# A change to a kernel

A Trainium2 kernel in raw Bass. Each change is traced through the code before it is run; then its result is given, and at the end why.

## The inputs

From the reference program:

~~~python
D_MODEL = 1024
BATCH = 1
SEQ = 2048
DEPTH = 1
HEAD_DIM = 64
ATTN_GROUPS = ((128, 1), (512, 4), (2048, 16))
N_ATTN_GROUPS = len(ATTN_GROUPS)
HEADS_PER_GROUP = 8
N_ATTN_HEADS = N_ATTN_GROUPS * HEADS_PER_GROUP
ATTN_OUT_WIDTH = HEADS_PER_GROUP * HEAD_DIM
QKV_WIDTH = 3 * N_ATTN_HEADS * HEAD_DIM
BLOCK = 128
REL_BUCKETS = 32
REL_MAX_DIST = 2048
SSM_WIDTH = D_MODEL // 2
SSM_GROUP = 16
SSM_GROUPS = SSM_WIDTH // SSM_GROUP
SSM_STATE = 64
IN_WIDTH = QKV_WIDTH + SSM_WIDTH + 2 * D_MODEL
N_EXPERTS = 32
TOP_K = 4
D_FF = D_MODEL
SWIGLU_LIMIT = 7.0
SWIGLU_ALPHA = 1.702
EPS = 1e-6
kernel_name = "hybrid_dilated_attn_s5_moe_block"
~~~

The reference program's inputs, by name, type and shape:

~~~text
x: float32 [1, 2048, 1024]
g_mix: float32 [1, 1024]
w_in: float32 [1, 1024, 7168]
q_gain: float32 [1, 3, 64]
k_gain: float32 [1, 3, 64]
rel_bias: float32 [32, 24]
ssm_a_re: float32 [1, 32, 64]
ssm_a_im: float32 [1, 32, 64]
ssm_log_dt: float32 [1, 32]
ssm_b_re: float32 [1, 32, 64, 16]
ssm_b_im: float32 [1, 32, 64, 16]
ssm_c_re: float32 [1, 32, 16, 64]
ssm_c_im: float32 [1, 32, 16, 64]
ssm_d: float32 [1, 512]
w_glu: float32 [1, 512, 512]
b_glu: float32 [1, 512]
w_attn_proj: float32 [1, 512, 1024]
w_ssm_proj: float32 [1, 512, 1024]
w_out: float32 [1, 1024, 1024]
g_ffn: float32 [1, 1024]
w_router: float32 [1, 1024, 32]
b_router: float32 [1, 32]
w_gate_up: float32 [1, 32, 1024, 2048]
b_gate_up: float32 [1, 32, 2048]
w_down: float32 [1, 32, 1024, 1024]
b_down: float32 [1, 32, 1024]
~~~

## The kernel

This version passes the check below. Parts that the changes do not touch are left out, as marked.

~~~python
from contextlib import ExitStack
import numpy as np
import concourse.bass as bass
from concourse import mybir
ALU = mybir.AluOpType
ACT = mybir.ActivationFunctionType
AX = mybir.AxisListType
F32 = mybir.dt.float32
F32R = mybir.dt.float32r
I32 = mybir.dt.int32
U32 = mybir.dt.uint32
ds = bass.ds
P = 128
D = 1024
KD = D // P
S = 2048
NT = S // P
DH = 64
GROUPS = ((128, 1), (512, 4), (2048, 16))
HG = 8
AW = HG * DH
# ... lines 22 to 24 left out
CH = 512
NCH = S // CH
NBLK = CH // P
# ... lines 28 to 33 left out
PAIRS = SG // 2
# ... lines 35 to 40 left out
LARGE, MIDDLE, SMALL = 384, 320, 256
# ... lines 42 to 47 left out
class Tools:
# ... lines 49 to 56 left out
    def sem(self, name):
        self.taken.append(self.nc.alloc_semaphore(f"{self.tag}_{name}"))
        return self.taken[-1]
    def give_back(self):
        for sem in self.cleared:
            self.nc.release_semaphore(sem)
        Tools.used = Tools.used + self.taken
    def clear_used(self, pool):
        for sem in Tools.used:
            pool.sem_clear(sem)
        self.cleared, Tools.used = Tools.used, []
    def sems(self, names):
        return [self.sem(n) for n in names.split()]
class Steps:
    def __init__(self, eng, sem, base=0):
        self.eng, self.sem, self.base, self.n = eng, sem, base, 0
    def __call__(self, ins):
        self.n += 1
        ins.then_inc(self.sem, 1)
        self.eng.wait_ge(self.sem, self.base + self.n)
def stop_until(eng, sem, value, tick):
    eng.wait_ge(sem, value)
# ... lines 79 to 83 left out
        t_ = Tools(nc, ctx, "cst")
# ... lines 85 to 97 left out
def project(nc, x, g_row, w_in, ident, ssm, rel_bias, onehot, prm, rho, s5_d, rows_d, rep_d, u_d, qkv_d, gate_d,
            pads, fills):
    XR, RAW, RING, OR, OB = 3, 4, 9, 3, 6
# ... lines 101 to 107 left out
    BP = 4
# ... lines 109 to 120 left out
    with ExitStack() as ctx:
        t_ = Tools(nc, ctx, "prj")
        hh, hl = (t_.sb(n, [P, KD, S], F32R) for n in ("hh", "hl"))
        raw = [t_.sb(f"raw{r}", [P, AW]) for r in range(RAW)]
        wh, wl = (t_.sb(n, [P, RING, AW], F32R) for n in ("wh", "wl"))
        xt = [t_.sb(f"x{r}", [P, D]) for r in range(XR)]
        gb = t_.sb("gb", [P, D])
        sq = t_.sb("sq", [P, AW])
        ot = [t_.sb(f"o{r}", [P, AW]) for r in range(OR)]
# ... lines 130 to 133 left out
        hss, hms, hrms, hrstd = (t_.sb(n, [P, 2, HG]) for n in ("hss", "hms", "hrms", "hrstd"))
        pt = [t_.ps(f"t{h}") for h in range(2)]
# ... lines 136 to 141 stand in the diff
            "g_in ss_ready ms_ready rms_ready rstd_ready h_ready turned hh_ready hl_ready wh_ready wl_ready "
            "w_free mm o_ready summed sq_ready hss_ready hms_ready hrms_ready hrstd_ready")
        tab_out = [t_.sem(f"tab_out{z}") for z in range(2)]
# ... lines 145 to 148 left out
        cpad_out = [t_.sem(f"cpad_out{z}") for z in range(2)]
# ... lines 150 to 165 left out
        hot = [t[0:BUCKETS + 1, at:at + STEPS_W] for t, at in ((xt[0], 128), (xt[1], 0), (xt[1], 512))]
        rows = [t[0:HG, at:at + STEPS_W] for t, at in ((xt[2], 0), (xt[2], 512), (gb, 0))]
# ... lines 168 to 170 left out
        inm = [place(xt[2], 2 * W * z, 2, W) for z in range(2)]
        itmp = [place(gb, W * n, TS, SC) for n in range(2)]
# ... lines 173 to 178 stand in the diff
        def splits_at(m, t):
            if m + 1 == NM:
                return []
            first = (m + 1) * KD
            return [first] if t == 5 else list(range(first + 1, first + KD)) if t == NT - 1 else []
        with nc.Block() as block:
            @block.gpsimd
            def _(pool):
# ... lines 187 to 193 left out
                def output_map(p):
# ... lines 195 to 198 left out
                    flat = lambda t: t.rearrange("p j c -> p (j c)")
# ... lines 200 to 204 left out
                    pool.tensor_tensor(cpad[z][:, 1, :], flat(ctmp[0]), flat(ctmp[1]), ALU.add).then_inc(cpad_ready, 1)
                    pool.wait_ge(cpad_ready, p + 1)
                def input_map(p):
# ... lines 208 to 210 left out
                    flat = lambda t: t.rearrange("p j c -> p (j c)")
# ... lines 212 to 216 left out
                    pool.tensor_tensor(inm[z][:, 1, :], flat(itmp[0]), flat(itmp[1]), ALU.add).then_inc(inm_ready, 1)
# ... lines 218 to 224 left out
            def _(sp):
# ... lines 226 to 234 stand in the diff
                    sp.dma_start(xt[b % XR][:, :], x[b * P:(b + 1) * P, :]).then_inc(x_in[b % XR], 16)
                def store(n):
                    m, t = divmod(n, NT)
                    kind, _, where = mats[m]
                    sp.wait_ge(o_ready, n + 1)
                    if kind == GATE:
                        f, c = divmod(t, NCH)
                        dst = gate_d[:, where * (AW // P) + f, c * CH:(c + 1) * CH]
                    elif kind == U:
                        dst = u_d[t * P:(t + 1) * P, :]
                    else:
                        dst = qkv_d[where[0], t * P:(t + 1) * P, where[1], :]
                    sp.dma_start(dst, ot[n % OR][:, :]).then_inc(o_out[n % OR], 16)
# ... lines 248 to 272 left out
                def store_rows():
                    sp.wait_ge(rows_saved, NG)
# ... lines 275 to 285 stand in the diff
                    for t in range(NT):
# ... lines 287 to 289 left out
                        if n:
                            store(n - 1)
                        ahead = min(NS, (m + 1) * KD + RAW + (0 if t < 6 else 1))
# ... lines 293 to 329 left out
                for r in range(OR):
                    sp.wait_ge(o_out[r], 16 * len(range(r, NM * NT, OR)))
            @block.tensor
            def _(pe):
                def turn(b):
                    pe.wait_ge(h_ready, b + 1)
                    for h in range(2):
                        if b:
                            pe.wait_ge(hl_ready, 2 * (b - 1) + h + 1)
                        for k in range(4):
                            last = pe.transpose(pt[h][:, k * P:(k + 1) * P],
                                                xt[b % XR][:, (4 * h + k) * P:(4 * h + k + 1) * P], ident[:, :])
                        last.then_inc(turned, 1)
# ... lines 343 to 360 left out
                turn(0)
# ... lines 362 to 368 stand in the diff
                        if n >= OB:
# ... lines 370 to 375 stand in the diff
                                f, c = divmod(t, NCH)
                                cols, toks = slice(f * P, (f + 1) * P), slice(c * CH, (c + 1) * CH)
                                pairs = ((wh[:, s % RING, cols], hh[:, k, toks]), (wh[:, s % RING, cols], hl[:, k, toks]),
                                         (wl[:, s % RING, cols], hh[:, k, toks]))
                            else:
                                toks = slice(t * P, (t + 1) * P)
                                pairs = ((hh[:, k, toks], wh[:, s % RING, :]), (hh[:, k, toks], wl[:, s % RING, :]),
                                         (hl[:, k, toks], wh[:, s % RING, :]))
# ... lines 384 to 400 left out
            def _(act):
                act.dma_start(gb[:, :], on_rows(g_row, P)).then_inc(g_in, 16)
                def square(b):
                    act.wait_ge(x_in[b % XR], 16 * (b // XR) + 16)
                    if b >= 2:
                        act.wait_ge(ms_ready, b - 1)
                    for h in range(2):
                        if b or h:
                            act.wait_ge(ss_ready, 2 * b + h)
                        act.activation(sq[:, :], xt[b % XR][:, h * AW:(h + 1) * AW], ACT.Square,
                                       accum_out=ss[:, 2 * (b % 2) + h:2 * (b % 2) + h + 1]).then_inc(ss_ready, 1)
                def root(b):
                    act.wait_ge(ms_ready, b + 1)
                    act.activation(rms[:, b % 2:b % 2 + 1], ms[:, b % 2:b % 2 + 1], ACT.Sqrt).then_inc(rms_ready, 1)
                def high(b):
                    for h in range(2):
                        act.wait_ge(turned, 2 * b + h + 1)
# ... lines 418 to 431 stand in the diff
                    if kind == Q:
# ... lines 433 to 437 left out
                        act.activation(hrms[:, i % 2, :], hms[:, i % 2, :], ACT.Sqrt).then_inc(hrms_ready, 1)
# ... lines 439 to 457 stand in the diff
                        if n:
                            leave(n - 1)
                        for s in splits_at(m, t):
                            split(s)
# ... lines 462 to 467 left out
                leave(NM * NT - 1)
# ... lines 469 to 475 stand in the diff
                        dve.wait_ge(rms_ready, b - 1)
                    tt(ms[:, z], ss[:, 2 * (b % 2):2 * (b % 2) + 1], ss[:, 2 * (b % 2) + 1:2 * (b % 2) + 2],
# ... lines 478 to 483 stand in the diff
                    if b == 0:
                        dve.wait_ge(g_in, 16)
                    stt(xt[b % XR][:, :], xt[b % XR][:, :], rstd[:, z], gb[:, :], ALU.mult, ALU.mult).then_inc(h_ready, 1)
                def low(b):
                    for h in range(2):
                        part = (slice(None), slice(4 * h, 4 * h + 4), slice(b * P, (b + 1) * P))
                        dve.wait_ge(hh_ready, 2 * b + h + 1)
                        tt(hl[part], pt[h][:, :].rearrange("p (k n) -> p k n", k=4), hh[part].bitcast(F32),
# ... lines 492 to 498 stand in the diff
                        return
# ... lines 500 to 509 left out
                    if n >= OR:
                        dve.wait_ge(o_out[n % OR], 16 * (n // OR))
# ... lines 512 to 524 left out
                def square(re, im, a, b, t):
                    tt(t[0], a, a, ALU.mult)
                    tt(t[1], b, b, ALU.mult)
                    go(tt(t[2], a, b, ALU.mult))
                    tt(re, t[0], t[1], ALU.subtract)
                    go(tsc(im, t[2], 2.0, None, ALU.mult))
# ... lines 531 to 628 left out
                def save_pair(p):
# ... lines 630 to 639 left out
                    go_on(tt(skip, skip, dsk[:, p:p + 1].to_broadcast([2 * SC, SC]), ALU.mult))
                    tt(first_[:, 0:SC], first_[:, 0:SC], skip, ALU.add).then_inc(first_saved, 1)
# ... lines 642 to 655 stand in the diff
                            leave(n - 1)
                        if (m, t - 1) in pair_at:
                            save_pair(pair_at[m, t - 1])
                        for s in splits_at(m, t):
                            split(s)
# ... lines 661 to 672 left out
def s5(nc, u_d, ident, rho, s5_d, y_out):
    tab_d, cpad_d, inT_d, first_d = s5_d
    BP = 4
    NB = PAIRS // BP
# ... lines 677 to 679 left out
    with ExitStack() as ctx:
        t_ = Tools(nc, ctx, "s5")
# ... lines 682 to 698 left out
        tok_in = [t_.sem(f"tok_in{f}") for f in range(NB)]
        tab_in, map_in, cpad_in, f_in, y_stored = ([t_.sem(f"{n}{z}") for z in range(2)] for n in (
# ... lines 701 to 705 left out
        with nc.Block() as block:
            @block.sync
            def _(sp):
# ... lines 709 to 730 left out
                def store(b):
                    sp.wait_ge(o_saved, 4 * (b + 1))
                    sp.dma_start(y_out[:, b, :], yT[b % 2][:, :]).then_inc(y_stored[b % 2], 16)
# ... lines 734 to 739 left out
                load_outputs(1)
# ... lines 741 to 749 stand in the diff
            @block.gpsimd
# ... lines 751 to 837 left out
            def _(act):
                def save_inputs(p):
# ... lines 840 to 843 left out
                    act.activation(u8[b % 2][:, q, :, :, :].rearrange("p h k n -> p (h k) n"), ps_t[:, :, :],
                                   ACT.Copy).then_inc(u8_ready, 1)
                def save_states(b, n):
# ... lines 847 to 849 left out
                    act.activation(xs[:, 2 * n:2 * n + 2, :, :], ps_x[n][:, :, :, :], ACT.Copy).then_inc(x_saved, 1)
# ... lines 851 to 869 left out
            def _(dve):
                tt, stt = dve.tensor_tensor, dve.scalar_tensor_tensor
                go = Steps(dve, step_v)
                def scan(b):
# ... lines 874 to 889 left out
                    dve.tensor_tensor_scan(flat(z_out), flat(decay), flat(z_in), 0.0, ALU.mult, ALU.add).then_inc(scanned, 1)
# ... lines 891 to 905 left out
                def flat(t):
                    return t[:, :, :, :].rearrange("p r q n -> p (r q n)")
# ... lines 908 to 934 left out
def attention(nc, qkv_d, q_gain, k_gain, rep_d, ident, pieces, spare, att_d):
    NB, PR = 6, 3
# ... lines 937 to 943 left out
    with ExitStack() as ctx:
        t_ = Tools(nc, ctx, "att")
# ... lines 946 to 956 left out
        raw = [t_.sb(f"raw{r}", [P, 2 * AW]) for r in range(PR)]
# ... lines 958 to 961 left out
        blk_in = [t_.sem(f"blk_in{r}") for r in range(NB)]
        ao_out = [t_.sem(f"ao_out{z}") for z in range(AO)]
        raw_in = [t_.sem(f"raw_in{r}") for r in range(PR)]
        bias_in = [t_.sem(f"bias_in{g}") for g in range(len(GROUPS))]
        (gain_in, gain_ready, high, low, zeros, q_turned, q_ready, k_turned, k_ready, k_kept, s_mm, s_read, p_ready, t_mm, pt_ready, pv_mm,
         o_saved) = t_.sems("gain_in gain_ready high low zeros q_turned q_ready k_turned k_ready k_kept s_mm s_read p_ready t_mm "
# ... lines 968 to 973 left out
        with nc.Block() as block:
            @block.sync
            def _(sp):
# ... lines 977 to 979 left out
                def load(n):
                    g, row, step, _ = blocks[n]
                    if n >= NB:
                        sp.wait_ge(pv_mm, PB * (n - NB + 2))
                    sp.dma_start(blk[n % NB][:, :, :], qkv_d[g, row:row + (P - 1) * step + 1:step, :, :]).then_inc(
# ... lines 985 to 996 left out
                for n in range(NBL):
                    if n + NB - 1 < NBL:
                        load(n + NB - 1)
                    if n % 2 == 0 and n // 2 < len(pieces):
                        r = n // 2
                        if r >= PR:
                            sp.wait_ge(low, r - PR + 1)
                        sp.dma_start(raw[r % PR][:, :], pieces[r][0]).then_inc(raw_in[r % PR], 16)
# ... lines 1005 to 1011 left out
            def _(pool):
# ... lines 1013 to 1015 left out
                for n in range(NBL):
# ... lines 1017 to 1021 left out
                    if n % 2 and n // 2 < len(pieces):
                        r = n // 2
                        _, h, l = pieces[r]
                        pool.wait_ge(raw_in[r % PR], 16 * (r // PR) + 16)
                        pool.tensor_copy(h, raw[r % PR][:, :]).then_inc(high, 1)
                        pool.wait_ge(high, r + 1)
                        pool.tensor_tensor(l, raw[r % PR][:, :], h.bitcast(F32), ALU.subtract).then_inc(low, 1)
            @block.tensor
            def _(pe):
                def turn_q(n):
                    pe.wait_ge(blk_in[n % NB], 16 * (n // NB) + 16)
# ... lines 1033 to 1093 left out
            def _(act):
                act.wait_ge(zeros, 2)
                def save_q(n):
                    act.wait_ge(q_turned, n + 1)
                    for e in range(2):
                        rows = slice(DH * e, DH * e + DH)
                        act.activation(qz[n % 2][rows, e:HG:2, :], qk[rows, :, :], ACT.Copy).then_inc(q_ready, 1)
# ... lines 1101 to 1110 left out
                def save_o(n):
                    act.wait_ge(pv_mm, PB * (n + 1))
                    act.activation(ao[n % AO][:, :, 0:DH], ob[n % 2][:, :].rearrange("p (h d) -> p h d", h=HG),
                                   ACT.Copy).then_inc(o_saved, 1)
# ... lines 1115 to 1163 left out
                        save_p(step - 2)
def mix(nc, ident, yT_d, att_d, gate_d, weights, b_glu, w_out, spare, mixed_d):
# ... lines 1166 to 1172 stand in the diff
        ring = [t_.sb(f"ring{r}", [P, 2, CH]) for r in range(GR)]
        gh, gl, wsh, wsl, wah, wal = weights
        bg = t_.sb("bg", [P, KA])
        a_at, c_at, m_at = KA * CH, KA * CH + 2 * NG * HG * RW, KA * CH + 2 * NG * HG * RW + 2 * AW
        y = spare[:, 0:a_at].rearrange("p (k n) -> p k n", k=KA)
        yh, yl, ah, al = ([t_.sb(f"{n}{z}", [P, KA, CH], F32R) for z in range(2)] for n in ("yh", "yl", "ah", "al"))
# ... lines 1179 to 1183 left out
        low, den, rden = ([t_.sb(f"{n}{z}", [P, HG]) for z in range(2)] for n in ("low", "den", "rden"))
# ... lines 1185 to 1189 left out
        ring_in = [t_.sem(f"ring_in{r}") for r in range(GR)]
        a_in = [t_.sem(f"a_in{z}") for z in range(2)]
        mx_out = [t_.sem(f"mx_out{r}") for r in range(MR)]
        (bg_in, y_in, yh_ready, yl_ready, glu_mm, sig, gated, y2h_ready, y2l_ready, step, added,
# ... lines 1194 to 1201 stand in the diff
                def load_gates(t):
                    c, o = divmod(t, NO)
                    r = t % GR
                    if t >= GR:
                        sp.wait_ge(weighed_a, t - GR + 1)
                        sp.wait_ge(weighed_b, t - GR + 1)
# ... lines 1208 to 1214 stand in the diff
                        sp.wait_ge(combined, n - 1)
                    for g in range(NG):
                        sp.dma_start(a[n % 2][g][:, :, :].rearrange("p h w -> p (h w)"),
                                     att_d[g, n * P:(n + 1) * P, :]).then_inc(a_in[n % 2], 16)
                def store(t):
                    c, o = divmod(t, NO)
                    sp.wait_ge(mx_ready, t + 1)
                    sp.dma_start(mixed_d[:, o, c * CH:(c + 1) * CH], mx[t % MR][:, :]).then_inc(mx_out[t % MR], 16)
                load_y(0)
# ... lines 1224 to 1248 stand in the diff
                    sp.wait_ge(mx_out[r], 16 * len(range(r, NCH * NO, MR)))
            @block.tensor
            def _(pe):
                def turn(n):
                    pe.wait_ge(combined, n + 1)
                    if n >= 2:
                        pe.wait_ge(al_ready, n - 1)
# ... lines 1256 to 1268 stand in the diff
                        last.then_inc(glu_mm, 1)
                def product(c, o, j):
                    z, t = c % 2, c * NO + o
# ... lines 1272 to 1281 stand in the diff
                    last.then_inc(mm, 1)
                glu(0, range(KA // 2))
                turn(0)
                glu(0, range(KA // 2, KA))
                turn(1)
                product(0, 0, 0)
                product(0, 1, 0)
                turn(2)
                turn(3)
                for c in range(NCH):
                    more = c + 1 < NCH
# ... lines 1293 to 1318 stand in the diff
                        act.wait_ge(combined, n - 1)
                    act.activation(wgt[n % 2][:, :, :], dif[n % 2][:, :, :], ACT.Exp).then_inc(w_ready, 1)
                def save(n):
                    act.wait_ge(turned, n + 1)
                    act.activation(ah[n // NBLK % 2][:, :, n % NBLK * P:(n % NBLK + 1) * P], pt[n % 2][:, :, :],
                                   ACT.Copy).then_inc(ah_ready, 1)
                split_y(0)
# ... lines 1326 to 1331 left out
                sigmoid(0, 2)
                sigmoid(0, 3)
                split_gated(0)
                save(1)
                weigh(2)
                weigh(3)
                save(2)
# ... lines 1339 to 1368 stand in the diff
                    dve.wait_ge(a_in[z], 16 * NG * (n // 2) + 16 * NG)
                    m = [x[:, :, DH] for x in a[z]]
                    chain(tt(low[z][:, :], m[0], m[1], ALU.min))
                    chain(tt(low[z][:, :], low[z][:, :], m[2], ALU.min))
                    for g in range(NG):
                        last = tt(dif[z][:, g, :], low[z][:, :], m[g], ALU.subtract)
                    last.then_inc(dif_ready, 1)
                def combine(n):
# ... lines 1377 to 1397 left out
                def save(n):
                    part_ = (slice(None), slice(None), slice(n % NBLK * P, (n % NBLK + 1) * P))
                    z = n // NBLK % 2
                    dve.wait_ge(ah_ready, n + 1)
                    tt(al[z][part_], pt[n % 2][:, :, :], ah[z][part_].bitcast(F32), ALU.subtract).then_inc(al_ready, 1)
# ... lines 1403 to 1425 left out
                compare(2)
                compare(3)
                combine(2)
                combine(3)
                save(2)
                save(3)
                for c in range(NCH):
# ... lines 1433 to 1453 stand in the diff
                for t in range(NCH * NO):
# ... lines 1455 to 1457 left out
def route(nc, x, mixed_d, w, g_row, w_router, b_router, ident, upper, ones, acc_d, h2_d, slots_d,
          table_d):
    with ExitStack() as ctx:
        t_ = Tools(nc, ctx, "rt")
        wh, wl = (t_.sb(n, [P, KD, D], F32R) for n in ("wh", "wl"))
# ... lines 1463 to 1480 left out
        both, upto, before = (t_.sb(n, [P, 3 * NE]) for n in ("both", "upto", "before"))
# ... lines 1482 to 1488 left out
        x_in = [t_.sem(f"x_in{z}") for z in range(2)]
        x1_out = [t_.sem(f"x1_out{z}") for z in range(2)]
        h2_out = [t_.sem(f"h2_out{z}") for z in range(2)]
        tick = t_.sem("tick")
# ... lines 1493 to 1497 left out
        with nc.Block() as block:
# ... lines 1499 to 1515 left out
            def _(act):
# ... lines 1517 to 1520 left out
                def normalise(t, z):
                    act.wait_ge(ms_ready, t + 1)
                    act.activation(rms[:, :], ms[:, :], ACT.Sqrt).then_inc(rms_ready, 1)
                    act.dma_start(rows(acc_d, t), x1[z][:, :]).then_inc(x1_out[z], 16)
                    act.wait_ge(h2_ready, t + 3)
                    act.dma_start(rows(h2_d, t), h2[z][:, :]).then_inc(h2_out[z], 16)
                def save(t):
                    for h in range(2):
                        act.wait_ge(turned, 2 * t + h + 3)
                        if h == 0:
                            act.wait_ge(lg_mm, t + 1)
                        act.activation(h2T[:, 4 * h:4 * h + 4, :], pt[h][:, :].rearrange("p (k n) -> p k n", k=4),
                                       ACT.Copy).then_inc(h2T_ready, 1)
# ... lines 1534 to 1537 left out
                def split(t, i, z, first=False):
                    if not first:
                        act.wait_ge(mm, 2 * t - 2)
                    act.wait_ge(x_in[z], 32 * i + 32)
                    act.activation(mh[z][:, :], mt[z][:, :], ACT.Copy).then_inc(mh_ready, 1)
# ... lines 1543 to 1549 left out
                for k in range(KD):
                    act.activation(wh[:, k, :], w[:, k, :], ACT.Copy).then_inc(wh_ready, 1)
# ... lines 1552 to 1570 left out
            def _(pe):
                pe.sem_inc(lg_mm, 1)
                pe.sem_inc(turned, 2)
                def project(t, z, h, first=False):
# ... lines 1575 to 1577 left out
                    for k in range(KD):
                        if first:
                            pe.wait_ge(wl_ready, k + 1)
# ... lines 1581 to 1584 left out
                def turn(t, z):
                    pe.wait_ge(h2_ready, t + 3)
                    for h in range(2):
                        if h == 0:
                            pe.wait_ge(h2T_ready, 2 * t + 2)
                        for k in range(4):
                            last = pe.transpose(pt[h][:, k * P:(k + 1) * P],
                                                h2[z][:, (4 * h + k) * P:(4 * h + k + 1) * P], ident[:, :])
                        last.then_inc(turned, 1)
# ... lines 1594 to 1644 left out
            def _(dve):
# ... lines 1646 to 1651 left out
                def normalise(t, z, i, chain):
                    dve.wait_ge(x1_out[z], 16 * i + 16)
                    dve.wait_ge(h2_out[z], 16 * i + 16)
                    dve.wait_ge(x_in[z], 32 * i + 32)
                    for h in range(2):
                        dve.wait_ge(mm, 2 * t + h + 1)
                        tt(x1[z][:, h * 512:(h + 1) * 512], po[z][h][:, :], xt[z][:, h * 512:(h + 1) * 512],
                           ALU.add).then_inc(x1_ready, 1)
                    dve.wait_ge(x1_ready, 2 * t + 6)
                    chain(dve.tensor_tensor_reduce(junk[:, :], x1[z][:, :], x1[z][:, :], 1.0, 0.0, ALU.mult, ALU.add,
                                                   ss[:, :]))
                    tsc(ms[:, :], ss[:, :], 1.0 / D, EPS, ALU.mult, ALU.add).then_inc(ms_ready, 1)
                    dve.wait_ge(rms_ready, t + 1)
                    chain(dve.reciprocal(rstd[:, :], rms[:, :]))
                    dve.wait_ge(turned, 2 * t + 2)
                    stt(h2[z][:, :], x1[z][:, :], rstd[:, :], gb[:, :], ALU.mult, ALU.mult).then_inc(h2_ready, 1)
                def split(t, z):
                    dve.wait_ge(mh_ready, t + 1)
                    tt(ml[z][:, :], mt[z][:, :], mh[z][:, :].bitcast(F32), ALU.subtract).then_inc(ml_ready, 1)
# ... lines 1671 to 1705 left out
                for k in range(KD):
                    dve.wait_ge(wh_ready, k + 1)
                    tt(wl[:, k, :], w[:, k, :], wh[:, k, :], ALU.subtract).then_inc(wl_ready, 1)
# ... lines 1709 to 1764 left out
def experts(nc, ident, w_gu, b_gu, w_down, b_down, h2_d, acc_d, slots_d, table_d):
    RAW = 4
    G3 = LARGE // P
    B6 = 2 * G3
    with ExitStack() as ctx:
        t_ = Tools(nc, ctx, "ex")
# ... lines 1771 to 1780 left out
        t1, sg, t2, t4, at = ([t_.sb(f"{n}{z}", [P, LARGE]) for z in range(2)] for n in ("t1", "sg", "t2", "t4", "at"))
# ... lines 1782 to 1785 left out
        wg_in = [t_.sem(f"wg_in{r}") for r in range(RAW)]
        wd_in = [t_.sem(f"wd_in{r}") for r in range(RAW)]
# ... lines 1788 to 1793 left out
        tick = t_.sem("tick")
# ... lines 1795 to 1799 left out
        def flat(w):
            return w if len(w.shape) == 2 else w.rearrange("p k j n -> p (k j n)")
        def counts_for(b, nb):
            return 1 if b < nb - 1 else 1 + B6 - nb
        with nc.Block() as block:
            @block.sync
            def _(sp):
# ... lines 1807 to 1827 left out
                with sp.Fori(0, n) as i:
# ... lines 1829 to 1838 left out
                    for f in range(RAW):
                        sp.wait_ge(wgl_ready, NF * i + NF - RAW + f + 1)
                        sp.wait_ge(wdl_ready, NF * i + NF - RAW + f + 1)
                        weights(e, f)
                for r in range(RAW):
                    sp.wait_ge(wg_in[r], n * (16 * NF // RAW) + 16)
                    sp.wait_ge(wd_in[r], n * (16 * NF // RAW) + 16)
# ... lines 1846 to 1890 left out
            def _(pe):
                pe.sem_inc(down_mm, 1)
                n0, n1, n = numbers(pe)
                def turn(i, b, nb):
                    g, h = divmod(b, 2)
                    if b >= 2:
                        pe.wait_ge(xl_ready, B6 * i + b - 1)
                    for k in range(4):
                        last = pe.transpose(gu[b % 2][:, k * P:(k + 1) * P],
                                            xg[:, g, (4 * h + k) * P:(4 * h + k + 1) * P], ident[:, :])
                    last.then_inc(turned, counts_for(b, nb))
# ... lines 1902 to 1951 left out
            def _(act):
                n0, n1, n = numbers(act)
                def split_gate_up(i, f, free=None):
                    if free is not None:
                        act.wait_ge(gu_mm, free)
                    act.wait_ge(wg_in[f % RAW], 16 * (NF // RAW) * i + 16 * (f // RAW) + 16)
                    act.activation(flat(wgh[f % 2][:, :, :, :]), flat(wg[f % RAW][:, :, :, :]), ACT.Copy).then_inc(
                        wgh_ready, 1)
                def split_down(i, f, free=None):
                    if free is not None:
                        act.wait_ge(down_mm, free)
                    act.wait_ge(wd_in[f % RAW], 16 * (NF // RAW) * i + 16 * (f // RAW) + 16)
                    act.activation(wdh[f % 2][:, :], wd[f % RAW][:, :], ACT.Copy).then_inc(wdh_ready, 1)
                def save_x(i, nb):
                    for b in range(nb):
                        g, h = divmod(b, 2)
                        act.wait_ge(turned, B6 * i + b + 1)
                        act.activation(xh[:, 4 * h:4 * h + 4, g * P:(g + 1) * P],
                                       gu[b % 2][:, :].rearrange("p (k n) -> p k n", k=4),
                                       ACT.Copy).then_inc(xh_ready, counts_for(b, nb))
# ... lines 1972 to 1992 left out
            def _(dve):
# ... lines 1994 to 1996 left out
                def split_gate_up(s, z, r):
                    dve.wait_ge(wgh_ready, s + 1)
                    tt(flat(wgl[z][:, :, :, :]), flat(wg[r][:, :, :, :]), flat(wgh[z][:, :, :, :]).bitcast(F32),
                       ALU.subtract).then_inc(wgl_ready, 1)
                def split_down(s, z, r):
                    dve.wait_ge(wdh_ready, s + 1)
                    tt(wdl[z][:, :], wd[r][:, :], wdh[z][:, :].bitcast(F32), ALU.subtract).then_inc(wdl_ready, 1)
                def save_x(i, nb):
                    for b in range(nb):
# ... lines 2006 to 2008 left out
                        tt(xl[part], gu[b % 2][:, :].rearrange("p (k n) -> p k n", k=4), xh[part].bitcast(F32),
                           ALU.subtract).then_inc(xl_ready, counts_for(b, nb))
                def tile(i, size):
# ... lines 2012 to 2018 left out
                    for f in range(NF):
# ... lines 2020 to 2034 left out
                        tt(atl[z][:, w], at[z][:, w], ath[z][:, w].bitcast(F32), ALU.subtract).then_inc(act_ready, 1)
# ... lines 2036 to 2058 left out
def hybrid_layer(nc, a, acc_d):
# ... lines 2060 to 2074 left out
    with ExitStack() as outer:
# ... lines 2076 to 2088 left out
        with ExitStack() as over:
            spare = Tools(nc, over, "wo").sb("spare", [P, KD * D])
            with ExitStack() as ctx:
                KA = AW // P
# ... lines 2093 to 2147 left out
~~~

## The check

Each version is built for the chip and then run in the instruction-level simulator with its race detector on. The run must end, and the outputs must be finite and agree with the reference within bounds. A version can fail by a data race, a semaphore race, a deadlock, NaN or inf, wrong values, a read of memory that it has not written, or a refusal by the build. The simulator fills memory that was never written with NaN and refuses most reads of bytes that still belong to an earlier tile.

## Change 1, to the kernel above

~~~diff
--- before.py
+++ after.py
@@ -136,6 +136,7 @@
         po = [t_.ps(f"p{n}") for n in range(OB)]
         x_in = [t_.sem(f"x_in{r}") for r in range(XR)]
         raw_in = [t_.sem(f"raw_in{r}") for r in range(RAW)]
+        first_in = [t_.sem(f"first_in{r}") for r in range(OR)]
         o_out = [t_.sem(f"o_out{r}") for r in range(OR)]
         (g_in, ss_ready, ms_ready, rms_ready, rstd_ready, h_ready, turned, hh_ready, hl_ready, wh_ready, wl_ready,
          w_free, mm, o_ready, summed, sq_ready, hss_ready, hms_ready, hrms_ready, hrstd_ready) = t_.sems(
@@ -173,6 +174,11 @@
         inT = place(gb, 2 * W, 2 * KT, P)
         first_ = sq[0:2 * SC, 0:W]
         skip = sq[0:2 * SC, W:W + SC]
+        def landed(s):
+            r = s % RAW
+            if RAW <= s < RAW + OR:
+                return ot[s - RAW], first_in[s - RAW], 16
+            return raw[r], raw_in[r], 16 * (s // RAW + 1 - (s >= RAW and r < OR))
         pair_at = {((CONST + p // 4), CONST_AT[p % 4]): p for p in range(PAIRS)}
         kinds = [k for k, _, _ in mats for _ in range(NT)]
         before = [sum(k == Q for k in kinds[:n]) for n in range(len(kinds) + 1)]
@@ -226,9 +232,10 @@
                 def load_slice(s):
                     m, k = divmod(s, KD)
                     col = mats[m][1]
-                    if s >= RAW:
+                    if s >= RAW + OR:
                         sp.wait_ge(wl_ready, s - RAW + 1)
-                    sp.dma_start(raw[s % RAW][:, :], w_in[k * P:(k + 1) * P, col:col + AW]).then_inc(raw_in[s % RAW], 16)
+                    buf, sem, _ = landed(s)
+                    sp.dma_start(buf[:, :], w_in[k * P:(k + 1) * P, col:col + AW]).then_inc(sem, 16)
                 def load_x(b):
                     if b >= XR:
                         sp.wait_ge(turned, 2 * (b - XR) + 2)
@@ -275,11 +282,13 @@
                     for g in range(NG):
                         sp.dma_start(rows_d[g * HG:(g + 1) * HG, :], rows[g]).then_inc(rows_out, 16)
                 load_x(0)
+                load_slice(0)
+                load_slice(1)
                 load_x(1)
-                for s in range(RAW):
+                for s in range(2, RAW + OR):
                     load_slice(s)
                 load_x(2)
-                for s in range(RAW, KD):
+                for s in range(RAW + OR, KD):
                     load_slice(s)
                 loaded = KD
                 for m in range(NM):
@@ -362,7 +371,7 @@
                 for m, (kind, _, _) in enumerate(mats):
                     for t in range(NT):
                         n = m * NT + t
-                        if m == 0 and t + 1 < NT:
+                        if m == 0 and 0 < t < NT - 1:
                             turn(t + 1)
                         if m == 0:
                             pe.wait_ge(hl_ready, 2 * t + 2)
@@ -370,6 +379,8 @@
                             pe.wait_ge(o_ready, n - OB + 1)
                         for k in range(KD):
                             s = m * KD + k
+                            if n == 0 and k == KD // 2:
+                                turn(1)
                             if t == 0:
                                 pe.wait_ge(wl_ready, s + 1)
                             if kind == GATE:
@@ -418,14 +429,15 @@
                         act.activation(hh[:, 4 * h:4 * h + 4, b * P:(b + 1) * P],
                                        pt[h][:, :].rearrange("p (k n) -> p k n", k=4), ACT.Copy).then_inc(hh_ready, 1)
                 def split(s):
-                    act.wait_ge(raw_in[s % RAW], 16 * (s // RAW) + 16)
+                    buf, sem, value = landed(s)
+                    act.wait_ge(sem, value)
                     if s >= RING:
                         m, k = divmod(s - RING, KD)
                         if k == KD - 1:
                             act.wait_ge(mm, m * NT + NT)
                         else:
                             act.wait_ge(w_free, m * (KD - 1) + k + 1)
-                    act.activation(wh[:, s % RING, :], raw[s % RAW][:, :], ACT.Copy).then_inc(wh_ready, 1)
+                    act.activation(wh[:, s % RING, :], buf[:, :], ACT.Copy).then_inc(wh_ready, 1)
                 def leave(n):
                     kind = kinds[n]
                     act.wait_ge(mm, n + 1)
@@ -439,19 +451,26 @@
                     else:
                         if n >= OR:
                             act.wait_ge(o_out[n % OR], 16 * (n // OR))
+                        else:
+                            act.wait_ge(wl_ready, RAW + n + 1)
                         if kinds[n - 1] == Q:
                             act.wait_ge(o_ready, n)
                         act.activation(ot[n % OR][:, :], po[n % OB][:, :],
                                        ACT.Sigmoid if kind == GATE else ACT.Copy).then_inc(o_ready, 1)
                 square(0)
                 root(0)
-                for s in range(KD):
+                split(0)
+                split(1)
+                square(1)
+                high(0)
+                root(1)
+                for s in range(2, KD):
                     split(s)
-                high(0)
+                high(1)
                 for m in range(NM):
                     for t in range(NT):
                         n = m * NT + t
-                        if m == 0 and t + 1 < NT:
+                        if m == 0 and 0 < t < NT - 1:
                             square(t + 1)
                             root(t + 1)
                             high(t + 1)
@@ -469,7 +488,7 @@
             @block.vector
             def _(dve):
                 tt, tsc, stt = dve.tensor_tensor, dve.tensor_scalar, dve.scalar_tensor_tensor
-                def normalise(b):
+                def mean(b):
                     z = slice(b % 2, b % 2 + 1)
                     dve.wait_ge(ss_ready, 2 * b + 2)
                     if b >= 2:
@@ -478,6 +497,8 @@
                        ALU.add).then_inc(summed, 1)
                     dve.wait_ge(summed, b + 1)
                     tsc(ms[:, z], ms[:, z], 1.0 / D, EPS, ALU.mult, ALU.add).then_inc(ms_ready, 1)
+                def normalise(b):
+                    z = slice(b % 2, b % 2 + 1)
                     dve.wait_ge(rms_ready, b + 1)
                     dve.reciprocal(rstd[:, z], rms[:, z]).then_inc(rstd_ready, 1)
                     dve.wait_ge(rstd_ready, b + 1)
@@ -492,7 +513,7 @@
                            ALU.subtract).then_inc(hl_ready, 1)
                 def split(s):
                     dve.wait_ge(wh_ready, s + 1)
-                    tt(wl[:, s % RING, :], raw[s % RAW][:, :], wh[:, s % RING, :].bitcast(F32), ALU.subtract).then_inc(
+                    tt(wl[:, s % RING, :], landed(s)[0][:, :], wh[:, s % RING, :].bitcast(F32), ALU.subtract).then_inc(
                         wl_ready, 1)
                 def leave(n):
                     if kinds[n] != Q:
@@ -642,14 +663,22 @@
                     dve.wait_ge(first_saved, p + 1)
                     if p + 2 < PAIRS:
                         blocks(p + 2)
+                mean(0)
                 normalise(0)
-                for s in range(KD):
+                split(0)
+                split(1)
+                mean(1)
+                low(0)
+                split(2)
+                normalise(1)
+                for s in range(3, KD):
                     split(s)
-                low(0)
+                low(1)
                 for m in range(NM):
                     for t in range(NT):
                         n = m * NT + t
-                        if m == 0 and t + 1 < NT:
+                        if m == 0 and 0 < t < NT - 1:
+                            mean(t + 1)
                             normalise(t + 1)
                             low(t + 1)
                         if n:
@@ -741,9 +770,9 @@
                 load_tok(3)
                 for b in range(2, NB):
                     load_maps(b)
+                for b in range(2, NB):
                     load_outputs(b)
-                    store(b - 2)
-                for b in range(NB - 2, NB):
+                for b in range(NB):
                     store(b)
                 for z in range(2):
                     sp.wait_ge(y_stored[z], 16 * NB // 2)
@@ -1166,7 +1195,9 @@
     KA = AW // P
     NO = D // P
     NG = len(GROUPS)
-    COMBINE_AT, TURN_AT, GLU_AT = (0, 2, 3), (1, 3, 4, 6), 4
+    COMBINE_AT, TURN_AT, SPLIT_AT = ((2, 3, 4, 5), (0, 1, 3, 4)), ((3, 4, 5, 6), (1, 3, 4, 5)), (1, 0)
+    GLU_AT = {2: (0, 1), 4: (2, 3)}
+    GATED_AT, LOAD_AT = (3, 5), ((2, 3, 4, 5), (1, 2, 4, 5))
     GR, MR, OB = 3, 3, 4
     with ExitStack() as ctx:
         t_ = Tools(nc, ctx, "mix")
@@ -1194,8 +1225,6 @@
          dif_ready, w_ready, combined, turned, ah_ready, al_ready, mm, weighed_a, weighed_b, mx_ready, wo_in) = t_.sems(
             "bg_in y_in yh_ready yl_ready glu_mm sig gated y2h_ready y2l_ready step added "
             "dif_ready w_ready combined turned ah_ready al_ready mm weighed_a weighed_b mx_ready wo_in")
-        def flat(t):
-            return t[:, :, :].rearrange("p k n -> p (k n)")
         with nc.Block() as block:
             @block.sync
             def _(sp):
@@ -1208,7 +1237,7 @@
                     sp.dma_start(ring[r][:, :, :], gate_d[:, o:2 * NO:NO, c * CH:(c + 1) * CH]).then_inc(ring_in[r], 16)
                 def load_y(c):
                     if c:
-                        sp.wait_ge(y2l_ready, c)
+                        sp.wait_ge(y2l_ready, KA * c)
                     sp.dma_start(y[:, :, :], yT_d[:, :, c * CH:(c + 1) * CH]).then_inc(y_in, 16)
                 def load_att(n):
                     if n >= 2:
@@ -1224,25 +1253,29 @@
                 load_att(0)
                 load_att(1)
                 sp.dma_start(bg[:, :], b_glu).then_inc(bg_in, 16)
-                for n in range(2, NBLK + 2):
-                    load_att(n)
                 for t in range(GR):
                     load_gates(t)
+                load_att(2)
+                load_att(3)
+                load_y(1)
+                load_att(4)
+                load_att(5)
                 for c in range(NCH):
                     for o in range(NO):
                         t = c * NO + o
-                        if o == 0 and c + 1 < NCH:
-                            load_y(c + 1)
+                        at = LOAD_AT[c > 0]
+                        if c + 1 < NCH and o in at and NBLK * (c + 1) + at.index(o) + 2 < NT:
+                            load_att(NBLK * (c + 1) + at.index(o) + 2)
+                        if o == 6 and c + 2 < NCH:
+                            load_y(c + 2)
                         if t + GR < NCH * NO:
                             load_gates(t + GR)
                         if c == NCH - 1 and o < 4:
                             if o == 0:
-                                sp.wait_ge(y2l_ready, NCH)
+                                sp.wait_ge(y2l_ready, KA * NCH)
                                 sp.wait_ge(turned, NT)
                             sp.dma_start(spare[:, 2 * o * D:2 * (o + 1) * D],
                                          w_out[:, 2 * o:2 * (o + 1), :].rearrange("p k n -> p (k n)")).then_inc(wo_in, 16)
-                        if c + 1 < NCH and o in TURN_AT and NBLK * (c + 1) + TURN_AT.index(o) + 2 < NT:
-                            load_att(NBLK * (c + 1) + TURN_AT.index(o) + 2)
                         store(t)
                 sp.wait_ge(wo_in, 64)
                 for r in range(MR):
@@ -1256,13 +1289,14 @@
                     for f in range(NFT):
                         last = pe.transpose(pt[n % 2][:, f, :], comb[n % 2][:, f * P:(f + 1) * P], ident[:, :])
                     last.then_inc(turned, 1)
-                def glu(c, parts=range(KA)):
+                def glu(c, parts):
                     z = c % 2
-                    pe.wait_ge(yl_ready, c + 1)
                     for f in parts:
                         if KA * c + f >= 2:
                             pe.wait_ge(sig, KA * c + f - 1)
                         for k in range(KA):
+                            if f == 0:
+                                pe.wait_ge(yl_ready, KA * c + k + 1)
                             for w, x in ((gh, yh), (gh, yl), (gl, yh)):
                                 last = pe.matmul(pg[f % 2][:, :], w[:, k, f * P:(f + 1) * P], x[z][:, k, :],
                                                  start=(k == 0 and w is gh and x is yh), stop=(k == KA - 1 and w is gl))
@@ -1272,10 +1306,12 @@
                     b = (2 * t + j) % OB
                     if t >= 2:
                         pe.wait_ge((weighed_b, weighed_a)[j], t - 1)
-                    if o == 0:
-                        pe.wait_ge(*((y2l_ready, c + 1), (al_ready, NBLK * c + NBLK))[j])
+                    if o == 0 and j == 1:
+                        pe.wait_ge(al_ready, NBLK * c + NBLK)
                     wh, wl, xh, xl = ((wsh, wsl, yh, yl), (wah, wal, ah, al))[j]
                     for k in range(KA):
+                        if o == 0 and j == 0:
+                            pe.wait_ge(y2l_ready, KA * c + k + 1)
                         for w, x in ((wh, xh), (wh, xl), (wl, xh)):
                             last = pe.matmul(po[b][:, :], w[:, k, o * P:(o + 1) * P], x[z][:, k, :],
                                              start=(k == 0 and w is wh and x is xh), stop=(k == KA - 1 and w is wl))
@@ -1293,26 +1329,29 @@
                     for o in range(NO):
                         if c or o >= 2:
                             product(c, o, 0)
-                        if more and o in TURN_AT:
-                            turn(NBLK * (c + 1) + TURN_AT.index(o))
+                        if more and o in TURN_AT[c > 0]:
+                            turn(NBLK * (c + 1) + TURN_AT[c > 0].index(o))
                         product(c, o, 1)
-                        if more and o == GLU_AT:
-                            glu(c + 1)
+                        if more and o in GLU_AT:
+                            glu(c + 1, GLU_AT[o])
             @block.scalar
             def _(act):
                 def split_y(c):
                     act.wait_ge(y_in, 16 * c + 16)
                     if c >= 2:
                         act.wait_ge(mm, 2 * NO * (c - 1))
-                    act.activation(flat(yh[c % 2]), flat(y), ACT.Copy).then_inc(yh_ready, 1)
+                    for k in range(KA):
+                        act.activation(yh[c % 2][:, k, :], y[:, k, :], ACT.Copy).then_inc(yh_ready, 1)
                 def sigmoid(c, f):
                     act.wait_ge(glu_mm, KA * c + f + 1)
                     if KA * c + f >= 2:
                         act.wait_ge(gated, KA * c + f - 1)
                     act.activation(sg[f % 2][:, :], pg[f % 2][:, :], ACT.Sigmoid, bias=bg[:, f:f + 1]).then_inc(sig, 1)
                 def split_gated(c):
-                    act.wait_ge(gated, KA * c + KA)
-                    act.activation(flat(yh[c % 2]), flat(y), ACT.Copy).then_inc(y2h_ready, 1)
+                    act.wait_ge(glu_mm, KA * c + KA)
+                    for k in range(KA):
+                        act.wait_ge(gated, KA * c + k + 1)
+                        act.activation(yh[c % 2][:, k, :], y[:, k, :], ACT.Copy).then_inc(y2h_ready, 1)
                 def weigh(n):
                     act.wait_ge(dif_ready, n + 1)
                     if n >= 2:
@@ -1339,30 +1378,49 @@
                 save(3)
                 for c in range(NCH - 1):
                     n = NBLK * (c + 1)
-                    weigh(n)
-                    split_y(c + 1)
-                    save(n)
-                    weigh(n + 1)
-                    weigh(n + 2)
-                    save(n + 1)
-                    save(n + 2)
-                    weigh(n + 3)
-                    for f in range(KA):
-                        sigmoid(c + 1, f)
+                    if c == 0:
+                        split_y(c + 1)
+                        weigh(n)
+                        weigh(n + 1)
+                        sigmoid(c + 1, 0)
+                        sigmoid(c + 1, 1)
+                        save(n)
+                        weigh(n + 2)
+                        save(n + 1)
+                        weigh(n + 3)
+                        sigmoid(c + 1, 2)
+                        sigmoid(c + 1, 3)
+                        save(n + 2)
+                    else:
+                        weigh(n)
+                        split_y(c + 1)
+                        save(n)
+                        weigh(n + 1)
+                        weigh(n + 2)
+                        sigmoid(c + 1, 0)
+                        sigmoid(c + 1, 1)
+                        save(n + 1)
+                        weigh(n + 3)
+                        save(n + 2)
+                        sigmoid(c + 1, 2)
+                        sigmoid(c + 1, 3)
                     split_gated(c + 1)
                     save(n + 3)
             @block.vector
             def _(dve):
                 tt = dve.tensor_tensor
                 def split_y(c):
-                    dve.wait_ge(yh_ready, c + 1)
-                    tt(flat(yl[c % 2]), flat(y), flat(yh[c % 2]).bitcast(F32), ALU.subtract).then_inc(yl_ready, 1)
+                    for k in range(KA):
+                        dve.wait_ge(yh_ready, KA * c + k + 1)
+                        tt(yl[c % 2][:, k, :], y[:, k, :], yh[c % 2][:, k, :].bitcast(F32), ALU.subtract).then_inc(yl_ready, 1)
                 def gate(c, f):
                     dve.wait_ge(sig, KA * c + f + 1)
                     tt(y[:, f, :], y[:, f, :], sg[f % 2][:, :], ALU.mult).then_inc(gated, 1)
                 def split_gated(c):
-                    dve.wait_ge(y2h_ready, c + 1)
-                    tt(flat(yl[c % 2]), flat(y), flat(yh[c % 2]).bitcast(F32), ALU.subtract).then_inc(y2l_ready, 1)
+                    for k in range(KA):
+                        dve.wait_ge(y2h_ready, KA * c + k + 1)
+                        tt(yl[c % 2][:, k, :], y[:, k, :], yh[c % 2][:, k, :].bitcast(F32), ALU.subtract).then_inc(
+                            y2l_ready, 1)
                 chain = Steps(dve, step)
                 def compare(n):
                     z = n % 2
@@ -1433,21 +1491,25 @@
                     more = c + 1 < NCH
                     for o in range(NO):
                         n = NBLK * (c + 1)
-                        if more and o == 1:
+                        at = COMBINE_AT[c > 0]
+                        if more and o in at:
+                            if at.index(o) == 0 or at[at.index(o) - 1] != GATED_AT[0]:
+                                compare(n + at.index(o))
+                            combine(n + at.index(o))
+                        if more and o == SPLIT_AT[c > 0]:
                             split_y(c + 1)
-                        if more and o in COMBINE_AT:
-                            compare(n + COMBINE_AT.index(o))
-                            combine(n + COMBINE_AT.index(o))
-                        if more and o == GLU_AT + 1:
-                            compare(n + 3)
-                            combine(n + 3)
-                            for f in range(KA):
-                                gate(c + 1, f)
+                        if more and o == GATED_AT[0]:
+                            compare(n + at.index(o) + 1)
+                            gate(c + 1, 0)
+                            gate(c + 1, 1)
+                        if more and o == GATED_AT[1]:
+                            gate(c + 1, 2)
+                            gate(c + 1, 3)
                         weighed(c * NO + o)
-                        if more and o == GLU_AT + 1:
+                        if more and o == GATED_AT[1]:
                             split_gated(c + 1)
-                        if more and o in TURN_AT:
-                            save(n + TURN_AT.index(o))
+                        if more and o in TURN_AT[c > 0]:
+                            save(n + TURN_AT[c > 0].index(o))
             @block.gpsimd
             def _(pool):
                 t_.clear_used(pool)
~~~

### Trace

Step 1. The diff, in order.
- `project` semaphores: adds `first_in`, one per `ot` buffer (OR = 3).
- `landed(s)`: slices 4, 5, 6 land in `ot[0..2]`, the others in `raw[s % 4]` with a new count.
- SP: `load_slice` waits from s = 7; the prologue order of x and slices changes.
- PE: `turn(1)` moves inside the n = 0 group at k = 4; later turns run at t = 1..14.
- ACT: `split` uses `landed`; `leave` gets `wl_ready`; the prologue covers block 1.
- DVE: `mean` is cut from `normalise`; prologue likewise.
- `s5` SP: maps, then outputs, then all stores.
- `mix`: new tables; `yh_ready`, `yl_ready`, `y2h_ready`, `y2l_ready` count 4 per chunk; `glu` is halved; SP, ACT and DVE orders change; `flat` is removed.

Step 2. Do the `raw_in` counts match? `16 * (s // RAW + 1 - (s >= RAW and r < OR))`: s = 0..3 give 16. s = 7 (r = 3) gives 32, the second DMA on `raw_in[3]`. s = 8 (r = 0) gives 16·(2+1−1) = 32, the second on `raw_in[0]`, since slice 4 went to `first_in[0]`. s = 11 gives 48, the third. Each equals the full total so far, so no partial DMA increment can meet it.

Buffer reuse: `load_slice(7)` waits for `wl_ready` 4, the last reader of slice 3. `load_slice(8)` waits for 5, beyond slice 0. `load_slice(11)` waits for 8, slice 7. Each covers the earlier reader; ACT's reads lie behind DVE's wait on `wh_ready`.

Step 3. Is `ot` free when `leave` writes it? ACT's `leave(0)` waits for `wl_ready` 5, so DVE has read slice 4; n = 1 and n = 2 wait for 6 and 7. ACT itself waited on `first_in`, so the DMA write is ordered. If matrix 0 is of kind Q, DVE writes `ot`, but group 0 has needed `wl_ready` 8 on PE before `mm` 1. The stores follow `o_ready`. This is closed. The kind of matrix 0 is in left-out lines, and both cases hold.

Step 4. Does the new prologue deadlock? ACT: square 0, root 0, split 0, 1, square 1, high 0, root 1, split 2–7, high 1. DVE: mean 0, normalise 0, split 0, 1, mean 1, low 0, split 2, normalise 1, split 3–7, low 1.
- root 0 needs `ms_ready` 1 (mean 0); normalise 0 needs root 0.
- high 0 needs `turned` 1 and 2: `turn(0)` needs `h_ready` 1.
- mean 1 needs `ss_ready` 4 (square 1), which ACT issues before high 0.
- root 1 needs `ms_ready` 2; low 0 needs high 0; split 2 on DVE needs ACT's split 2, after root 1.
- normalise 1 needs `rms_ready` 2, done.
- PE: `hl_ready` 2 from low 0, then `wl_ready` 1..4; `turn(1)` needs `h_ready` 2 and `hl_ready` 1, 2; then `wl_ready` 5..8.
- SP's slice 7 needs `wl_ready` 4, which needs only slices 0–3 and x 0, 1, all issued earlier.
No cycle appears.

Step 5. Does `turn(1)` inside an open accumulation harm it? The transposes write `pt[h]`, the open group `po[0]`. The names are two plus six [128, 512] fp32 tensors, one 2 KiB bank each, so no clear reaches `po[0]`; the Trainium skill's page on PSUM limits a first-matmul clear to the bank containing its output. `turn(1)` rewrites `pt` only after `hl_ready` 1 and 2.

At t = 1, `turn(2)` needs `h_ready` 3 (DVE's mean and normalise 2 at t = 1) and `hl_ready` 3, 4 (low 1). At t = 14 comes `turn(15)`; t = 15 has none. `mean(2)` waits for `rms_ready` 1 before slot 0 is rewritten. `rms` slot 0 is rewritten by root 2 after `ms_ready` 3, issued after normalise 0's waited reciprocal.

Step 6. `s5`: PAIRS/BP gives the batches; two `y_stored` and two map and `cpad` slots are named. Could `load_outputs` of a late batch need a store? Its wait is in left-out lines (709 to 730). With two `yT` buffers, batches 0 and 1 need no store to finish, and a two-slot reload of batch 3 would look back to batch 1. NB = 4 if `SG` is 32, which the inputs' `SSM_GROUPS` suggests. Nothing printed makes a cycle; the definitions stay unseen.

Step 7. `mix`, DVE schedule, n = 4(c+1). For c = 0: o = 1 split_y; o = 2 compare/combine 4; o = 3 compare/combine 5, compare 6, gates 0, 1, save 4; o = 4 combine 6, since `at[1]` is 3, save 5; o = 5 compare/combine 7, gates 2, 3, split_gated, save 6; o = 6 save 7. For c ≥ 1: o = 0 compare/combine n, split_y; o = 1 n+1, save n; o = 3 n+2, compare n+3, gates, save n+1; o = 4 combine n+3, save n+2; o = 5 gates, split_gated, save n+3. Every block is compared and combined exactly once.

Early `compare(6)` rewrites `dif[0]` after `combine(4)`; its wait on `w_ready` sits in left-out lines, but combining must consume weight 4. `compare(n+3)` likewise follows `combine(n+1)`.

Step 8. c = 0 across engines. PE `glu(1, (0, 1))` at o = 2 needs `yl_ready` 5..8 from DVE's o = 1. ACT `split_y(1)` needs `y_in` 32: `load_y(1)` waits for `y2l_ready` 4, chunk 0 of split_gated. DVE gate 0 needs `sig` 5; ACT reaches it after weigh 5, which needs compare 5, earlier at o = 3. Save 4 needs `turn(4)` at PE o = 3, with `combined` 5. Weigh 6 follows save 4; combine 6 on DVE comes after its save 4. Weigh 7 needs compare 7 at o = 5; sigmoid 2 follows; `glu(1, (2, 3))` was at o = 4. Save 6 needs `turn(6)` at o = 5, where `combined` 7 and `al_ready` 5 hold. split_gated and save 7 follow. This runs through.

Step 9. c = 1, where DVE blocks early. Combine 9 at o = 1 needs weigh 9, after ACT's save 8, after `turn(8)` at PE o = 1: `combined` 9 from o = 0, `al_ready` 7. `product(1, 1, 0)` before it needs only `weighed` 8, from t = 7. So it moves. `split_y(2)` needs `mm` 16 before rewriting `yh[0]`, and save 8 on `ah[0]` follows that wait.

SP: `load_att(10)` at o = 1 needs `combined` 9; 11 at o = 2 needs 10; 12 at o = 4 needs 11, done at DVE o = 3; 13 at o = 5 needs 12, done at o = 4. For c = 2 only 14 and 15 load. `load_y(2)` and `load_y(3)` come at o = 6 after `y2l_ready` 8 and 12, set at DVE o = 5.

Step 10. Per-k overwrites. ACT's `split_gated` rewrites `yh[:, k]` while `glu` might read it: `act.wait_ge(glu_mm, KA * c + KA)` closes this, and DVE's `yl` rewrite sits behind `y2h_ready`. `gate` changes `y[:, f]` after ACT's reads, since DVE waited for all four `yh_ready`. In `glu`, f = 0 waits for each k and f > 0 follows on the same engine; `product` waits per k at o = 0. The w_out load uses `KA * NCH` = 16. Any use of the removed `flat` in left-out lines cannot be seen; all printed uses are replaced.

Step 11. Weighing. No fault was found. The riskiest new access is slices 4–6 landing in `ot`; `act.wait_ge(wl_ready, RAW + n + 1)` closes it. Next is the split_gated rewrite, closed by the `glu_mm` wait. Remaining doubt lies in left-out lines: the `s5` load waits and the `mix` prologue. The forecast is a pass.

Verdict before the run: it passes the check (chance of passing: 84 in 100).

### Result

The version passed the check. It also gave the right result on a Trainium2 chip.

## Why change 1 passed

A near version deadlocked:

~~~text
DeadlockException: Deadlock detected!
simulate(): machine quiescent with 36 timeline(s) still parked — deadlock:
  core 0 I-17899: parked on SemWait { wait: SyncWait { sync_type: semaphore, id: 252, ant_name: Some("mix_weighed_a"), wait_mode: sem_ge_imm, wait_value: Some(4), wait_reg: None }, receive_overhead_ns: 0 }
  core 0 I-18366: parked on SemWait { wait: SyncWait { sync_type: semaphore, id: 253, ant_name: Some("mix_weighed_b"), wait_mode: sem_ge_imm, wait_value: Some(4), wait_reg: None }, receive_overhead_ns: 29 }
[cut]
~~~

From that version to this one:

~~~diff
--- before.py
+++ after.py
@@ -1198,5 +1198,5 @@
     COMBINE_AT, TURN_AT, SPLIT_AT = ((2, 3, 4, 5), (0, 1, 3, 4)), ((3, 4, 5, 6), (1, 3, 4, 5)), (1, 0)
     GLU_AT = {2: (0, 1), 4: (2, 3)}
-    GATED_AT, LOAD_AT = (3, 5), ((3, 4, 5, 6), (1, 2, 4, 5))
+    GATED_AT, LOAD_AT = (3, 5), ((2, 3, 4, 5), (1, 2, 4, 5))
     GR, MR, OB = 3, 3, 4
     with ExitStack() as ctx:
@@ -1264,4 +1264,7 @@
                     for o in range(NO):
                         t = c * NO + o
+                        at = LOAD_AT[c > 0]
+                        if c + 1 < NCH and o in at and NBLK * (c + 1) + at.index(o) + 2 < NT:
+                            load_att(NBLK * (c + 1) + at.index(o) + 2)
                         if o == 6 and c + 2 < NCH:
                             load_y(c + 2)
@@ -1274,7 +1277,4 @@
                             sp.dma_start(spare[:, 2 * o * D:2 * (o + 1) * D],
                                          w_out[:, 2 * o:2 * (o + 1), :].rearrange("p k n -> p (k n)")).then_inc(wo_in, 16)
-                        at = LOAD_AT[c > 0]
-                        if c + 1 < NCH and o in at and NBLK * (c + 1) + at.index(o) + 2 < NT:
-                            load_att(NBLK * (c + 1) + at.index(o) + 2)
                         store(t)
                 sp.wait_ge(wo_in, 64)
~~~

The easiest place to break is `mix`, chunk 0, at o = 3. There DVE runs `compare(n + at.index(o) + 1)`, which is compare 6, before `weighed(3)`. Compare 6 waits on `a_in[0]` for block 6.

In the near version `LOAD_AT[0]` was (3, 4, 5, 6), and the load stood after `load_gates(t + GR)`. At t = 3 SP therefore first ran `load_gates(6)`, whose waits want `weighed_a` and `weighed_b` at 6 − 3 + 1 = 4, and only then `load_att(6)`. Count 4 needs the work of t = 3, which on DVE stands behind compare 6. That closes the cycle.

The message shows a wait for `mix_weighed_a` at 4, which fits SP in `load_gates(6)`, and one for `mix_weighed_b` at 4, which fits PE in `product(0, 5, 0)` (t − 1 = 4). It does not name the engines, so this pairing is likely.

The version that passed issues `load_att(6)` at o = 2, ahead of `load_gates(5)`. It needs `combined` 5, which DVE's combine 4 gives at o = 2. By the printed order either edit alone seems to break the cycle (not run). The rule comes from the code: waits on one queue block what follows them.

The trace in hindsight. The forecast was right. Steps 4, 8 and 9 carried it by tracing the queues' order, but the closest risk was left unexamined. Step 8 followed chunk 0 across PE, ACT and DVE without asking when SP issues `load_att(6)` against the `load_gates` waits. Step 9 did this kind of check for loads 10 to 13 only, and against `combined` alone.

Step 6 rested on left-out lines, with NB = 4 inferred (512 / 16 = 32 groups, 16 pairs, 4 batches). Step 7 left the `dif` reuse wait to left-out lines, and steps 3 and 10 noted unseen lines too. The pass settles those doubts for the simulator, and the correct chip run agrees.

To carry over. When a consumer is moved earlier in a software-pipelined loop, check that the DMA queue issues its load before any wait on that queue which the consumer's own later work must satisfy, and do this separately for the first chunk's table.
